# A change to a kernel

A Trainium2 kernel in raw Bass. Each change is traced through the code before it is run; then its result is given, and at the end why.

## The inputs

From the reference program:

~~~python
D_MODEL = 1024
BATCH = 1
SEQ = 256
DEPTH = 2
MLA_HEADS = 8
MLA_Q_LORA = 256
MLA_KV_LORA = 128
MLA_NOPE = 64
MLA_ROPE = 32
MLA_V = 64
MLA_WIDTH = MLA_HEADS * MLA_V
DIFF_HEADS = 4
DIFF_HEAD_DIM = 64
DIFF_WIDTH = DIFF_HEADS * 2 * DIFF_HEAD_DIM
DIFF_ROT = DIFF_HEAD_DIM // 4
ROPE_THETA = 500000.0
Q_BLOCK = 128
DEEPNORM_ALPHA = (2 * DEPTH) ** 0.25
DEEPNORM_BETA = (8 * DEPTH) ** -0.25
LN_EPS = 1e-5
RMS_EPS = 1e-6
IN_SPLITS = (MLA_Q_LORA, MLA_KV_LORA, MLA_ROPE, MLA_WIDTH,
             DIFF_WIDTH, DIFF_WIDTH, DIFF_WIDTH, DIFF_WIDTH, 2 * D_MODEL)
IN_COLS = sum(IN_SPLITS)
GRID_W = 64
CTX_LEN = 256
N_MIXERS = 2
N_HEADS = 16
N_KV_HEADS = 4
HEAD_DIM = 64
GROUP = N_HEADS // N_KV_HEADS
Q_WIDTH = N_HEADS * HEAD_DIM
KV_WIDTH = N_KV_HEADS * HEAD_DIM
WINDOW = 128
BLOCK = 128
SPAN = BLOCK + 2 * WINDOW
ROPE_BASE = 10000.0
AXIS_DIM = HEAD_DIM // 2
FOURIER_GROUPS = 4
FOURIER_GROUP_CH = D_MODEL // FOURIER_GROUPS
D_FF = 2816
N_MOD = 9
NEG_INF = -1e30
def setup_inputs(seed=0):
    out = dict(first_inputs(seed))
    for name, value in second_inputs(seed + 1).items():
        if name != "x":
            out[name + "_2"] = value
    return out
def setup_inputs(seed=0):
    import zlib
    import numpy as np
    out = dict(_drawn_inputs(seed))
    spreads = {}
    factors = {'g_q': 8.0,
     'w_q_up': 3.138,
     'g_kv': 8.0,
     'w_kv_up': 2.707,
     'diff_lambda': 3.002,
     'g_diff': 8.0,
     'w_branch_a': 2.687,
     'b_merge': 8.0,
     'mod_b_2': 4.091,
     'attn_bqkv_2': 8.0,
     'attn_sink_2': 8.0}
    for name, (base, spread) in spreads.items():
        noise = np.random.default_rng([zlib.crc32(name.encode()), seed]).standard_normal(out[name].shape)
        drawn = base * np.exp(spread * noise) if base else spread * noise
        out[name] = __import__('jax').numpy.asarray(drawn.astype(out[name].dtype))
    for name, factor in factors.items():
        out[name] = (out[name] * factor).astype(out[name].dtype)
    return out
~~~

## The kernel

This version passes the check below. Parts that the changes do not touch are left out, as marked.

~~~python
import math
from contextlib import ExitStack, contextmanager
import numpy as np
import concourse.bass as bass
from concourse import mybir
F32 = mybir.dt.float32
F32R = mybir.dt.float32r
ACT = mybir.ActivationFunctionType
ALU = mybir.AluOpType
AX = mybir.AxisListType
P = 128
TOK = 256
NT = TOK // P
D = 1024
KD = D // P
LAYERS = 2
Q_LORA, KV_LORA, ROPE = 256, 128, 32
HEADS, NOPE, DV = 8, 64, 64
QK = NOPE + ROPE
DHEADS, DD = 4, 64
DROT = DD // 4
LOW = Q_LORA + KV_LORA + ROPE
WIDE = 4608
GATE_A, Q_D, K_D, V_D, GATE_B, GATES = 0, 512, 1024, 1536, 2048, 2560
IN_COLS = LOW + WIDE
MLA_SCALE = 1.0 / math.sqrt(QK)
DIFF_SCALE = 1.0 / math.sqrt(DD)
DEEPNORM = (2 * LAYERS) ** 0.25
LN_EPS, RMS_EPS, DIFF_EPS = 1e-5, 1e-6, 1e-5
AH, AKV, AD = 16, 4, 64
# ... lines 31 to 34 left out
FF = 2816
FC = 256
N_FC = FF // FC
KF = FF // P
N_MOD = 9
MOD_COLS = N_MOD * KD
# ... lines 41 to 44 left out
PIECE = 1024
LOAD = 2 * PIECE
RAW_PIECES = 2 * RAW_SLOTS
SPLIT_SLOTS = 4
LEAD = SPLIT_SLOTS - 1
MOD_RING = 2
ACC = ["acc0", "acc1", "acc2", "acc3"]
# ... lines 52 to 57 stand in the diff
        self.value, self.steps = {}, {}
    def next(self, name, n=1):
        self.value[name] = self.value.get(name, 0) + n
        self.steps[name] = self.steps.get(name, 0) + n
        return self.value[name]
    def now(self, name):
        return self.value.get(name, 0)
    @contextmanager
    def loop(self, eng, times, per):
        before, steps = dict(self.value), dict(self.steps)
# ... lines 68 to 76 left out
def program(nc, a, out, blocks=2):
    with ExitStack() as ctx:
        scope = [ctx]
        def sb(name, shape, dt=F32):
            return scope[0].enter_context(nc.sbuf_tensor(name, shape, dt))
        def sem(name):
            return ctx.enter_context(nc.semaphore(name))
        bank = {b: ctx.enter_context(nc.psum_tensor(b, [P, 512], F32)) for b in BANKS}
        raw = sb("raw", [P, RAW_SLOTS, LOAD])
        w_hi = sb("w_hi", [P, SPLIT_SLOTS, PIECE], F32R)
        w_lo = sb("w_lo", [P, SPLIT_SLOTS, PIECE], F32R)
        x = sb("x", [P, NT, D])
        xT_hi = sb("xT_hi", [P, KD, TOK], F32R)
        xT_lo = sb("xT_lo", [P, KD, TOK], F32R)
# ... lines 91 to 100 left out
        mod_ctx = sb("mod_ctx", [P, MOD_COLS])
# ... lines 102 to 107 left out
        gains = sb("gains", [P, 4])
        free = sb("free", [P, len(BANKS) + 3])
        neg_mean = sb("neg_mean", [P, NT])
        x_sum = sb("x_sum", [P, NT, 2])
# ... lines 112 to 115 left out
        turned = sb("turned", [P, 2, 512])
# ... lines 117 to 124 left out
        low = sb("low", [P, NT, LOW])
# ... lines 126 to 130 left out
        cT_hi = sb("cT_hi", [P, 3, TOK], F32R)
        cT_lo = sb("cT_lo", [P, 3, TOK], F32R)
        lam_sum = sb("lam_sum", [P, LAYERS * 2])
        low_sq = sb("low_sq", [P, 4])
# ... lines 135 to 139 left out
        diff_sq = sb("diff_sq", [P, DHEADS * NT])
# ... lines 141 to 144 left out
        probs = work[:, 0:2048].rearrange("p (s n) -> p s n", s=4)
        probsT = work[:, 2048:3072].rearrange("p (s k q) -> p s k q", s=2, k=NT)
        lam_rows = work[:, 0:LAYERS * 4 * DD]
# ... lines 148 to 159 stand in the diff
        scope[0] = ffn_scope
        hT_hi = sb("hT_hi", [P, KF, TOK], F32R)
        hT_lo = sb("hT_lo", [P, KF, TOK], F32R)
# ... lines 163 to 182 left out
        spectrum = sb("spectrum", [P, NT, FGROUPS, 2 * FCH])
# ... lines 184 to 189 stand in the diff
        full = {b: sem(b + "_full") for b in BANKS}
        moved = {b: sem(b + "_moved") for b in BANKS}
# ... lines 192 to 194 left out
        piece_done = sem("piece_done")
# ... lines 196 to 202 left out
        x_ready = sem("x_ready")
# ... lines 204 to 210 left out
        low_std = sem("low_std")
# ... lines 212 to 222 left out
        diff_var = sem("diff_var")
# ... lines 224 to 229 stand in the diff
        lam_exp = sem("lam_exp")
# ... lines 231 to 305 left out
                def down(at):
                    load(two(D), w_down[l, j, :, at, :])
# ... lines 308 to 381 left out
        def _(pe):
            c = Counts()
            piece_at, turn_at = [0], [0]
            def piece():
                pe.wait_ge(lo_ready, c.next("piece") + RAW_PIECES)
                piece_at[0] += 1
                return (piece_at[0] - 1) % SPLIT_SLOTS
# ... lines 389 to 391 left out
            def landed(*names):
                for b in names:
                    pe.wait_ge(moved[b], c.now(b) + 1)
# ... lines 395 to 400 stand in the diff
                return nc.tensor.matmul(dst, xl, wh, start=False, stop=stop)
# ... lines 402 to 408 stand in the diff
                            m = nc.tensor.transpose(dst[:, k * TOK + t * P:k * TOK + t * P + P],
# ... lines 410 to 442 left out
            m.then_inc(full[b], 1)
# ... lines 444 to 451 stand in the diff
                project(ACC[0:2], 4, n=LOW, after=after)
# ... lines 453 to 531 left out
                for h in range(HEADS):
                    ready = c.now(SCORE[h % 2]) + 1
                    if h + 1 < HEADS:
                        scores(h + 1)
                    pe.wait_ge(moved[SCORE[h % 2]], ready)
                    turned_in[h] = turn_probs(probs[:, h % 4, :])
                    if h:
# ... lines 539 to 545 stand in the diff
                            m = nc.tensor.matmul(dst[:, t * TOK:t * TOK + TOK], qkdT[r, h, t * P:t * P + P],
                                                 qkdT[r, DHEADS + h, :], start=True, stop=True)
# ... lines 548 to 559 stand in the diff
                landed(*ACC[0:2])
                pe.wait_ge(y_ready, c.next("y"))
                after = turn(lambda t, k: wide[:, t, GATE_A + k * P:GATE_A + k * P + P] if k < 4
# ... lines 563 to 576 left out
            def ffn(after, mods, then=None):
# ... lines 578 to 598 left out
                last = turn_hidden(0)
# ... lines 600 to 618 stand in the diff
                return turn(lambda t, k: x[:, t, k * P:k * P + P])
# ... lines 620 to 622 left out
            def attention(after):
# ... lines 624 to 676 left out
                after = turn(lambda t, k: qkv[:, t, k * P:k * P + P])
                for n in range(2):
# ... lines 679 to 685 stand in the diff
# ... lines 686 to 691 left out
# ... lines 692 to 698 stand in the diff
# ... lines 699 to 705 left out
            after = ffn(turn_x(), True, turn_ctx_in)
# ... lines 707 to 713 left out
        def _(act):
# ... lines 715 to 726 left out
            def filled(b):
                act.wait_ge(full[b], c.next(b))
                return bank[b]
            def products(n):
                act.wait_ge(piece_done, c.next("piece", n) + SPLIT_SLOTS)
            def step(i):
                i.then_inc(act_step, 1)
                act.wait_ge(act_step, c.next("step"))
# ... lines 735 to 753 stand in the diff
                                 ACT.Copy).then_inc(moved[b], 1)
            b = next_turn()
# ... lines 756 to 762 left out
            def norm_root(x=x):
                for t in range(NT):
                    act.wait_ge(mean_ready, c.next("mean"))
                    step(nc.scalar.activation(squares[:, t, :], x[:, t, :], ACT.Square, bias=neg_mean[:, t:t + 1],
                                              accum_out=square_sum[:, t:t + 1]))
# ... lines 768 to 777 stand in the diff
                    for t in range(NT):
                        d = dst(t)
                        nc.scalar.activation(d, bank[banks[t]][:, 0:d.shape[-1]], ACT.Copy).then_inc(moved[banks[t]], 1)
# ... lines 781 to 784 left out
                for t in range(NT):
                    nc.scalar.activation(work[:, t * 512:t * 512 + Q_LORA], low[:, t, 0:Q_LORA], ACT.Square,
                                         accum_out=low_sq[:, t:t + 1])
                    m = nc.scalar.activation(work[:, t * 512 + Q_LORA:t * 512 + 384], low[:, t, Q_LORA:Q_LORA + KV_LORA], ACT.Square,
                                             accum_out=low_sq[:, 2 + t:3 + t])
                m.then_inc(low_sq_ready, 1)
                inverse_root(low_var, "low_var", low_inv[:], low_std)
                for n in range(4):
# ... lines 793 to 800 stand in the diff
                    for t in range(NT):
                        b = ACC[2 * half + t]
                        nc.scalar.activation(q_a[:, t, half * 384:half * 384 + 384], bank[b][:, 0:384], ACT.Copy).then_inc(moved[b], 1)
                split(4)
                products(4)
                for half in range(2):
                    for t in range(NT):
                        b = ACC[2 * half + t]
                        kv = bank[b][:].rearrange("p (h n) -> p h n", n=NOPE + DV)
                        nc.scalar.activation(k_a[:, t, 4 * half:4 * half + 4, 0:NOPE], kv[:, :, 0:NOPE], ACT.Copy).then_inc(kv_moved, 1)
                        nc.scalar.activation(v_a[:, t, half * 256:half * 256 + 256].rearrange("p (h n) -> p h n", n=DV),
# ... lines 812 to 818 stand in the diff
                for u in range(12):
                    b = next_turn()
                    if u % 2 == 0:
                        dst, width = (qkT[0:QK, 2 * u:2 * u + 2, :], QK) if u < 8 else (qkdT[:, 2 * (u - 8):2 * (u - 8) + 2, :], P)
# ... lines 823 to 829 stand in the diff
                                                 accum_out=row_sum[:, h, 2 * m_ + t:2 * m_ + t + 1])
                    m.then_inc(moved[b], 1)
                for h in range(HEADS):
# ... lines 833 to 846 stand in the diff
                        m = nc.scalar.activation(turned[:, h % 2, t * P:t * P + P], src[:, t * P:t * P + P], ACT.Square,
# ... lines 848 to 857 stand in the diff
                nc.scalar.preload_act_table(ACT.Sqrt)
# ... lines 859 to 868 stand in the diff
            def gate_rows():
                for n in range(2):
                    nc.scalar.activation(gate_row[:, n * 512:n * 512 + 512], filled(SCORE[n])[:], ACT.Copy).then_inc(moved[SCORE[n]], 1)
            def turn_modulated(mod, j):
# ... lines 873 to 880 stand in the diff
                    split(4)
                    products(4)
                    for t in range(NT):
                        nc.scalar.activation(silu_g[:, half, t, :], bank[ACC[2 * half + t]][:, FC:2 * FC], ACT.Silu).then_inc(silu_done, 1)
# ... lines 885 to 909 left out
            def attention():
# ... lines 911 to 922 left out
                def exps(h):
                    act.wait_ge(max_ready, c.next("max"))
                    for t in range(NT):
                        p = att_probs[:, h % 2, t, :]
                        nc.scalar.activation(p, p, ACT.Exp, bias=att_neg[:, h, t:t + 1], scale=ATT_SCALE, accum_out=att_sum[:, h, t:t + 1])
                    nc.scalar.activation(sink_exp[:, h, :], att_neg[:, h, :], ACT.Exp, bias=sink[:, h:h + 1]).then_inc(exps_ready, 1)
                exps(0)
                for h in range(AH):
                    if h + 1 < AH:
                        exps(h + 1)
                    for t in range(NT):
                        b = next_turn()
                        if t == 0:
                            nc.scalar.activation(att_probsT[:, h % 2, t, :, :].rearrange("p k q -> p (k q)"), filled(b)[:], ACT.Copy).then_inc(moved[b], 1)
# ... lines 937 to 942 stand in the diff
                c.next("piece", 24)
# ... lines 944 to 950 stand in the diff
                        if g % 2 == 0:
                            nc.scalar.activation(spectrum[:, t, g, :], filled(b)[:], ACT.Copy).then_inc(moved[b], 1)
# ... lines 953 to 955 left out
                turn_plain(xT_hi)
# ... lines 957 to 972 stand in the diff
# ... lines 973 to 977 left out
        def _(dve):
# ... lines 979 to 996 left out
            def step(i):
                i.then_inc(dve_step, 1)
                dve.wait_ge(dve_step, c.next("step"))
            def filled(b):
                dve.wait_ge(full[b], c.next(b))
                return bank[b]
            def products(n):
                dve.wait_ge(piece_done, c.next("piece", n) + SPLIT_SLOTS)
# ... lines 1005 to 1022 stand in the diff
                w = 2 * half
                r0 = rot[:, 0, 0:heads * w].rearrange("p (h n) -> p h n", h=heads)
# ... lines 1025 to 1045 left out
            for j in range(3):
                v = modb[:, :, (3 * j + 1) * KD:(3 * j + 2) * KD]
                m = nc.vector.tensor_scalar(v, v, 1.0, None, ALU.add)
# ... lines 1049 to 1055 stand in the diff
                for t in range(NT):
                    dve.wait_ge(mean_ready, c.next("mean"))
                    nc.vector.scalar_tensor_tensor(out=scratch(t), in0=x[:, t, :], scalar=neg_mean[:, t:t + 1], in1=ln_rows[:, 0, :],
                                                   op0=ALU.add, op1=ALU.mult)
                    dve.wait_ge(std_ready, c.next("std"))
                    step(nc.vector.reciprocal(inv_std[:, t, 1:2], inv_std[:, t, 0:1]))
                    nc.vector.scalar_tensor_tensor(out=x[:, t, :], in0=scratch(t), scalar=inv_std[:, t, 1:2], in1=ln_rows[:, 1, :],
                                                   op0=ALU.mult, op1=ALU.add).then_inc(ready, 1)
# ... lines 1064 to 1086 left out
            def mod_store(l, at, ctx_too):
                src = filled("score1")
                if ctx_too:
# ... lines 1090 to 1098 stand in the diff
                                         cols[:, bass.ds(l + G_KV, 1)], diff_gain[:, bass.ds(l, 1)])):
                    nc.vector.tensor_copy(gains[:, i:i + 1], src)
                split_and_mod(8, range(8), True)
                dve.wait_ge(low_sq_ready, c.next("low_sq"))
# ... lines 1103 to 1121 left out
                for n in range(4):
                    split_and_mod(4, range(2 * n, 2 * n + 2), True)
                    products(4)
                    for t in range(NT):
                        b = ACC[n % 2 * 2 + t]
                        nc.vector.tensor_tensor(wide[:, t, GATES + n * 512:GATES + n * 512 + 512], bank[b][:],
# ... lines 1128 to 1135 stand in the diff
                dve.wait_ge(moved["acc3"], c.next("acc3 moved", 6) + 1)
# ... lines 1137 to 1153 left out
                for u in range(12):
                    b = next_turn()
                    if u % 2:
                        dst, width = (qkT[0:QK, 2 * u:2 * u + 2, :], QK) if u < 8 else (qkdT[:, 2 * (u - 8):2 * (u - 8) + 2, :], P)
                        nc.vector.tensor_copy(dst.rearrange("p h n -> p (h n)"), filled(b)[0:width, :]).then_inc(moved[b], 1)
                    else:
                        c.next(b)
                scored = {}
# ... lines 1162 to 1168 stand in the diff
                    nc.vector.tensor_scalar(neg_max[:, h, 0:n], row_max[:, h, 0:n], -scale, None, ALU.mult).then_inc(max_ready, 1)
# ... lines 1170 to 1190 left out
                def gate_diff_values(h):
                    dve.wait_ge(diff_sq_ready, c.next("diff_sq"))
                    src = filled(ACC[h % 2])
                    for t in range(NT):
# ... lines 1195 to 1206 stand in the diff
                    p0, p1 = (probs[:, h % 2 * 2 + i, :].rearrange("p (t k) -> p t k", t=NT) for i in range(2))
# ... lines 1208 to 1210 left out
                    for t in range(NT):
                        m = nc.vector.scalar_tensor_tensor(out=p0[:, t, :], in0=p1[:, t, :], scalar=row_inv[:, h, 2 + t:3 + t],
# ... lines 1213 to 1218 stand in the diff
                        gate_diff_values(h - 1)
                gate_diff_values(DHEADS - 1)
                nc.vector.tensor_scalar(diff_inv[:], diff_sq[:], 1.0 / (2 * DD), DIFF_EPS, ALU.mult, ALU.add).then_inc(diff_var, 1)
# ... lines 1222 to 1227 left out
                m.then_inc(y_ready, 1)
# ... lines 1229 to 1235 stand in the diff
                    products(4)
# ... lines 1237 to 1243 stand in the diff
                m.then_inc(merged_ready, 1)
                turn_plain(xT_hi, xT_lo)
# ... lines 1246 to 1266 stand in the diff
                    v = (3 * j + 2) * KD + k
                    m = nc.vector.tensor_scalar(gate_diag[:, k, :], ident[:], mod[:, v:v + 1], factor, ALU.mult, ALU.mult)
                m.then_inc(diag_ready, 1)
# ... lines 1270 to 1289 stand in the diff
            def ffn(x, ready, mod, j, mods=None, rows=32, then=False):
# ... lines 1291 to 1323 left out
                split(KF - 8 - (LEAD if ready is None else 0))
# ... lines 1325 to 1332 stand in the diff
                for n in range(3):
# ... lines 1334 to 1382 left out
                def maxima(h):
                    for t in range(NT):
                        b = SCORE[t]
                        nc.vector.tensor_tensor_reduce(out=att_probs[:, h % 2, t, :], in0=filled(b)[:], in1=band[:, t, :], scale=1.0,
                                                       scalar=-3.0e38, op0=ALU.add, op1=ALU.max, accum_out=att_max[:, h, t:t + 1]).then_inc(moved[b], 1)
                    dve.wait_ge(moved[SCORE[1]], c.now(SCORE[1]) + 1)
                    nc.vector.tensor_scalar(att_neg[:, h, :], att_max[:, h, :], -ATT_SCALE, neg_sink[:, h:h + 1], ALU.mult, ALU.min).then_inc(max_ready, 1)
# ... lines 1390 to 1410 left out
                scale_values(AH - 1)
# ... lines 1412 to 1424 stand in the diff
                        m = nc.vector.tensor_scalar(xmT[:, k, :], src[:, i * TOK:i * TOK + TOK], lat[:, 4 * KD + k:4 * KD + k + 1],
# ... lines 1426 to 1428 left out
                for t in range(NT):
                    for g in range(FGROUPS):
                        b = ACC[g]
                        if g % 2:
                            nc.vector.tensor_copy(spectrum[:, t, g, :], filled(b)[:]).then_inc(moved[b], 1)
                        else:
                            c.next(b)
# ... lines 1436 to 1443 stand in the diff
            ffn(x, x_ready, mod_lat[:, 0, :], 0, mods=(0, 2), then=True)
# ... lines 1445 to 1459 left out
    at = np.arange(TOK)
# ... lines 1461 to 1491 left out
~~~

## The check

Each version is built for the chip and then run in the instruction-level simulator with its race detector on. The run must end, and the outputs must be finite and agree with the reference within bounds. A version can fail by a data race, a semaphore race, a deadlock, NaN or inf, wrong values, a read of memory that it has not written, or a refusal by the build. The simulator fills memory that was never written with NaN and refuses most reads of bytes that still belong to an earlier tile.

## Change 1, to the kernel above

~~~diff
--- before.py
+++ after.py
@@ -52,6 +52,7 @@
 TURN = ["turn0", "turn1"]
 SCORE = ["score0", "score1"]
 BANKS = ACC + TURN + SCORE
+DIFF_BANKS = [SCORE, ACC[2:]]
 C_LAT, C_CTX, G_Q, G_KV, G_DIFF, N_SMALL = 0, KD, 2 * KD, 2 * KD + 4, 2 * KD + 6, 2 * KD + 8
 class Counts:
     def __init__(self):
@@ -148,12 +149,13 @@
         lam_prod = work[:, 512:512 + LAYERS * 2 * DD].rearrange("p (a d) -> p a d", d=DD)
         modb_rows = work[0:MOD_COLS, 1024:1024 + LAYERS * P].rearrange("p (l n) -> p l n", l=LAYERS)
         small_rows = work[0:N_SMALL, 1536:1536 + P]
-        rot = turned[:, :, 0:HEADS * ROPE]
+        rot = turned[:, 0:2, 0:HEADS * ROPE]
         gate_bias = qkT[:, 0:HEADS, :].rearrange("p h n -> p (h n)")
         second = ExitStack()
         scope[0] = second
         ctx_x = sb("ctx_x", [P, NT, D])
         gate_row = sb("gate_row", [P, D])
+        turned_more = sb("turned_more", [P, 2, 512])
         gate_diag = sb("gate_diag", [P, KD, P])
         gated = sb("gated", [P, NT, D])
         ffn_scope = second.enter_context(ExitStack())
@@ -184,6 +186,7 @@
         dft_ch = sb("dft_ch", [P, 2, 2 * FCH])
         dft_tok = sb("dft_tok", [P, NT, 2 * TOK])
         second.close()
+        places = [turned[:, 0, :], turned[:, 1, :], turned_more[:, 0, :], turned_more[:, 1, :]]
         k_twice = gated[:].rearrange("p c (t h n) -> p c t h n", t=NT, h=AKV)
         att_probs = att_work[:, 0:2048].rearrange("p (s t n) -> p s t n", s=2, t=NT)
         att_probsT = att_work[:, 2048:4096].rearrange("p (s t k q) -> p s t k q", s=2, t=NT, k=4)
@@ -224,6 +227,7 @@
         diff_std = sem("diff_std")
         y_ready = sem("y_ready")
         merged_ready = sem("merged_ready")
+        half_done = sem("half_done")
         mean_ready = sem("mean_ready")
         std_ready = sem("std_ready")
         lam_ready = sem("lam_ready")
@@ -395,6 +399,8 @@
             def next_turn():
                 turn_at[0] += 1
                 return TURN[(turn_at[0] - 1) % 2]
+            def turn_bank(g):
+                return next_turn() if g < 2 else SCORE[g - 2]
             def product(dst, xh, xl, wh, wl, start, stop):
                 nc.tensor.matmul(dst, xh, wh, start=start, stop=False)
                 nc.tensor.matmul(dst, xh, wl, start=False, stop=False)
@@ -402,7 +408,7 @@
             def turn(src):
                 after = []
                 for g in range(4):
-                    b = next_turn()
+                    b = turn_bank(g)
                     dst = take(b)
                     for k in range(2):
                         for t in range(NT):
@@ -444,8 +450,8 @@
             b = next_turn()
             m = nc.tensor.transpose(take(b)[:, 0:N_SMALL], small_rows, ident[0:N_SMALL, 0:N_SMALL])
             m.then_inc(full[b], 1)
-            per = {"piece": 64, "x": 2, "turn0": 19, "turn1": 19, "acc0": 16, "acc1": 16, "acc2": 10, "acc3": 10,
-                   "score0": 8, "score1": 14, "mod": 48, "low": 1, "q": 1, "k": 1, "rot": 1, "probs": DHEADS, "y": 1, "merged": 1}
+            per = {"piece": 64, "x": 2, "turn0": 16, "turn1": 16, "acc0": 16, "acc1": 16, "acc2": 12, "acc3": 12,
+                   "score0": 9, "score1": 15, "mod": 48, "low": 1, "q": 1, "k": 1, "rot": 1, "probs": DHEADS, "y": 1, "merged": 1}
             with c.loop(pe, LAYERS, per):
                 pe.wait_ge(x_ready, c.next("x", 2))
                 after = turn(lambda t, k: x[:, t, k * P:k * P + P])
@@ -539,7 +545,7 @@
                         head_values(h - 1)
                 def diff_scores(h):
                     for m_ in range(2):
-                        b = SCORE[m_]
+                        b = DIFF_BANKS[h % 2][m_]
                         dst = take(b)
                         r = slice(m_ * DD, m_ * DD + DD)
                         for t in range(NT):
@@ -548,12 +554,13 @@
                         m.then_inc(full[b], 1)
                 diff_scores(0)
                 head_values(HEADS - 1)
+                diff_scores(1)
                 diff_values = lambda h: values(h, turned_in[h], lambda kt: wide[:, kt, V_D + h * P:V_D + h * P + P], P)
                 for h in range(DHEADS):
-                    if h + 1 < DHEADS:
-                        diff_scores(h + 1)
                     pe.wait_ge(diff_probs, c.next("probs"))
                     turned_in[h] = turn_probs(probs[:, h % 2 * 2, :])
+                    if h + 2 < DHEADS:
+                        diff_scores(h + 2)
                     if h:
                         diff_values(h - 1)
                 diff_values(DHEADS - 1)
@@ -600,19 +607,28 @@
                 last_at = c.now(last) + 1
                 landed(*(b for b in TURN if b != last))
                 dst = [take(b) for b in ACC]
-                for k in range(KF):
+                def down(k, s, n):
+                    for t in range(NT):
+                        m = product(dst[2 * n + t][:], hT_hi[:, k, t * P:t * P + P], hT_lo[:, k, t * P:t * P + P],
+                                    w_hi[:, s, n * 512:n * 512 + 512], w_lo[:, s, n * 512:n * 512 + 512], k == 0, k == KF - 1)
+                    return m
+                for k in range(KF - 2):
                     if k == 4 and then:
                         after = then()
-                    if k == KF - 2:
-                        pe.wait_ge(moved[last], last_at)
                     if mods and k == KF // 2:
                         mod_sum(False)
                     s = piece()
-                    for t in range(NT):
-                        for n in range(2):
-                            m = product(dst[2 * n + t][:], hT_hi[:, k, t * P:t * P + P], hT_lo[:, k, t * P:t * P + P],
-                                        w_hi[:, s, n * 512:n * 512 + 512], w_lo[:, s, n * 512:n * 512 + 512], k == 0, k == KF - 1)
-                    m.then_inc(piece_done, 1)
+                    down(k, s, 0)
+                    down(k, s, 1).then_inc(piece_done, 1)
+                pe.wait_ge(moved[last], last_at)
+                slots = [piece(), piece()]
+                for n in range(2):
+                    for k, s in zip((KF - 2, KF - 1), slots):
+                        m = down(k, s, n)
+                        if n:
+                            m.then_inc(piece_done, 1)
+                    if n == 0:
+                        m.then_inc(half_done, 1)
                 return after
             def turn_x():
                 pe.wait_ge(x_ready, c.next("x", 2))
@@ -679,7 +695,7 @@
                     project(ACC[2 * n:2 * n + 2], 4, after=after if n == 0 else None)
             def fourier():
                 turn_x()
-                landed(*TURN)
+                landed(*TURN, *SCORE)
                 pe.wait_ge(dft_in, 32)
                 for t in range(NT):
                     for g in range(FGROUPS):
@@ -692,7 +708,7 @@
                 landed(*ACC)
                 after = []
                 for g in range(FGROUPS):
-                    b = next_turn()
+                    b = turn_bank(g)
                     dst = take(b)
                     for j in range(2):
                         for t in range(NT):
@@ -735,19 +751,21 @@
             def next_turn():
                 turn_at[0] += 1
                 return TURN[(turn_at[0] - 1) % 2]
+            def turn_bank(g):
+                return next_turn() if g < 2 else SCORE[g - 2]
             def turn_plain(hi, groups=range(4)):
                 for g in groups:
-                    src = filled(next_turn())
+                    src = filled(turn_bank(g))
                     nc.scalar.activation(hi[:, 2 * g:2 * g + 2, :].rearrange("p k n -> p (k n)"), src[:],
                                          ACT.Copy).then_inc(turn_hi, 1)
-            def turn_by_feature(slot, scales):
-                src = filled(next_turn())
+            def turn_by_feature(g, scales, place):
+                src = filled(turn_bank(g))
                 for i, (scale, shift) in enumerate(scales):
                     at = slice(i * TOK, i * TOK + TOK)
                     if shift is None:
-                        m = nc.scalar.activation(turned[:, slot, at], src[:, at], ACT.Copy, scale=scale)
+                        m = nc.scalar.activation(place[:, at], src[:, at], ACT.Copy, scale=scale)
                     else:
-                        m = nc.scalar.activation(turned[:, slot, at], src[:, at], ACT.Identity, bias=shift, scale=scale)
+                        m = nc.scalar.activation(place[:, at], src[:, at], ACT.Identity, bias=shift, scale=scale)
                 m.then_inc(turn_scaled, 1)
             b = next_turn()
             nc.scalar.activation(modb[:].rearrange("p l v -> p (l v)"), filled(b)[:, 0:LAYERS * MOD_COLS],
@@ -768,10 +786,11 @@
                     nc.scalar.activation(inv_std[:, t, 0:1], square_sum[:, t:t + 1], ACT.Sqrt, bias=eps[:], scale=1.0 / D).then_inc(std_ready, 1)
             split(LEAD)
             per = {"split": 64, "raw0": 8, "raw1": 8, "raw2": 8, "raw3": 8, "piece": 64, "step": NT,
-                   "turn0": 19, "turn1": 19, "acc0": 6, "acc1": 6, "acc3 moved": 10,
+                   "turn0": 16, "turn1": 16, "score0": 9, "score1": 15, "acc0": 6, "acc1": 6, "acc2": 2, "acc3": 2, "acc3 moved": 12,
                    "low_var": 1, "max": HEADS + DHEADS, "diff_var": 1, "mean": NT}
             with c.loop(act, LAYERS, per):
                 turn_plain(xT_hi)
+                c.next("score1", 4)
                 def chunk(banks, dst):
                     split(4)
                     products(4)
@@ -793,8 +812,8 @@
                     chunk(ACC[n % 2 * 2:n % 2 * 2 + 2], lambda t: wide[:, t, Q_D + 512 * n:Q_D + 512 * n + 512])
                 split(16)
                 c.next("piece", 16)
-                turn_by_feature(0, [(gains[:, k:k + 1], None) for k in range(2)])
-                turn_by_feature(1, [(gains[:, 2:3], None)])
+                turn_by_feature(0, [(gains[:, k:k + 1], None) for k in range(2)], places[0])
+                turn_by_feature(1, [(gains[:, 2:3], None)], places[1])
                 split(4)
                 products(4)
                 for half in range(2):
@@ -812,7 +831,7 @@
                                              kv[:, :, NOPE:NOPE + DV], ACT.Copy).then_inc(moved[b], 1)
                 nc.scalar.preload_act_table(ACT.Silu)
                 act.wait_ge(moved["acc3"], c.next("acc3 moved", 6) + 1)
-                c.next("acc3 moved", 3)
+                c.next("acc3 moved", 5)
                 nc.scalar.activation(wide[:, :, GATE_A:GATE_A + 512], wide[:, :, GATE_A:GATE_A + 512], ACT.Silu)
                 nc.scalar.activation(wide[:, :, GATE_B:GATE_B + 512], wide[:, :, GATE_B:GATE_B + 512], ACT.Silu).then_inc(silu_ready, 1)
                 nc.scalar.preload_act_table(ACT.Exp)
@@ -823,7 +842,8 @@
                         nc.scalar.activation(dst.rearrange("p h n -> p (h n)"), filled(b)[0:width, :], ACT.Copy).then_inc(moved[b], 1)
                     else:
                         c.next(b)
-                def exps(b, p, rows, h, m_, scale):
+                def exps(b, p, h, m_, scale):
+                    c.next(b)
                     for t in range(NT):
                         m = nc.scalar.activation(p[:, t * TOK:t * TOK + TOK], bank[b][:, t * TOK:t * TOK + TOK], ACT.Exp,
                                                  bias=neg_max[:, h, 2 * m_ + t:2 * m_ + t + 1], scale=scale,
@@ -833,14 +853,14 @@
                     c.next(ACC[h % 2])
                     c.next(next_turn())
                     act.wait_ge(max_ready, c.next("max"))
-                    exps(SCORE[h % 2], probs[:, h % 4, :], None, h, 0, MLA_SCALE)
+                    exps(SCORE[h % 2], probs[:, h % 4, :], h, 0, MLA_SCALE)
                     gate = wide[:, :, GATES + h * 256:GATES + h * 256 + 256]
                     m = nc.scalar.activation(gate, gate, ACT.Tanh, scale=0.5)
                 m.then_inc(gates_ready, 1)
                 def diff_exps(h):
                     act.wait_ge(max_ready, c.next("max"))
                     for m_ in range(2):
-                        exps(SCORE[m_], probs[:, h % 2 * 2 + m_, :], None, h, m_, DIFF_SCALE)
+                        exps(DIFF_BANKS[h % 2][m_], probs[:, h % 2 * 2 + m_, :], h, m_, DIFF_SCALE)
                 def diff_squares(h):
                     src = filled(ACC[h % 2])
                     for t in range(NT):
@@ -848,10 +868,11 @@
                                                  accum_out=diff_sq[:, NT * h + t:NT * h + t + 1])
                     m.then_inc(diff_sq_ready, 1)
                 diff_exps(0)
+                diff_exps(1)
                 for h in range(DHEADS):
-                    if h + 1 < DHEADS:
-                        diff_exps(h + 1)
                     c.next(next_turn())
+                    if h + 2 < DHEADS:
+                        diff_exps(h + 2)
                     if h:
                         diff_squares(h - 1)
                 diff_squares(DHEADS - 1)
@@ -859,10 +880,11 @@
                 inverse_root(diff_var, "diff_var", diff_inv[:], diff_std)
                 turn_plain(xT_hi, range(2))
                 for g in range(2):
-                    turn_by_feature(g, [(gains[:, 3:4], None)] * 2)
+                    turn_by_feature(2 + g, [(gains[:, 3:4], None)] * 2, places[g])
                 split(8)
                 c.next("piece", 8)
                 turn_plain(xT_hi)
+                c.next("score1", 2)
                 split(8)
                 c.next("piece", 8)
                 norm_root()
@@ -873,8 +895,8 @@
                 act.wait_ge(moved["score1"], c.now("score1") + 1)
                 scale, shift = (3 * j + 1) * KD, 3 * j * KD
                 for g in range(4):
-                    turn_by_feature(g % 2, [(mod[:, scale + k:scale + k + 1], mod[:, shift + k:shift + k + 1])
-                                            for k in (2 * g, 2 * g + 1)])
+                    turn_by_feature(g, [(mod[:, scale + k:scale + k + 1], mod[:, shift + k:shift + k + 1])
+                                            for k in (2 * g, 2 * g + 1)], places[g])
             def ffn(src, mods, then=None, last=False):
                 nc.scalar.preload_act_table(ACT.Silu)
                 def chunk(half):
@@ -937,6 +959,8 @@
                         else:
                             c.next(b)
                     c.next(ACC[h % 2])
+                for b in SCORE:
+                    c.next(b, AH)
                 nc.scalar.preload_act_table(ACT.Sqrt)
                 turn_plain(xT_hi)
                 split(8)
@@ -944,7 +968,7 @@
                 norm_root()
             def fourier():
                 for g in range(4):
-                    c.next(next_turn())
+                    c.next(turn_bank(g))
                 for t in range(NT):
                     for g in range(FGROUPS):
                         b = ACC[g]
@@ -957,16 +981,10 @@
                 split(8)
                 c.next("piece", 8)
                 norm_root()
-            c.next("score0", LAYERS * 8)
-            c.next("score1", LAYERS * 14)
             turn_modulated(mod_lat[:, 0, :], 0)
             ffn(x, True, (mod_ctx, 0))
             ffn(ctx_x, True, (mod_lat[:, 0, :], 1))
-            after = {b: c.now(b) + 1 + AH for b in SCORE}
             attention()
-            for b in SCORE:
-                c.next(b, AH)
-                assert c.now(b) == after[b]
             turn_modulated(mod_lat[:, 0, :], 2)
             ffn(x, True)
             turn_modulated(mod_lat[:, 1, :], 0)
@@ -1005,18 +1023,20 @@
             def next_turn():
                 turn_at[0] += 1
                 return TURN[(turn_at[0] - 1) % 2]
+            def turn_bank(g):
+                return next_turn() if g < 2 else SCORE[g - 2]
             def turn_plain(hi, lo, groups=range(4)):
                 for g in groups:
-                    b = next_turn()
+                    b = turn_bank(g)
                     c.next(b)
                     dve.wait_ge(turn_hi, c.next("hi"))
                     sl = lambda r: r[:, 2 * g:2 * g + 2, :].rearrange("p k n -> p (k n)")
                     nc.vector.tensor_tensor(sl(lo), bank[b][:], sl(hi).bitcast(F32), ALU.subtract).then_inc(moved[b], 1)
-            def turn_scaled_group(slot, hi, lo):
-                b = next_turn()
+            def turn_scaled_group(g, hi, lo, place):
+                b = turn_bank(g)
                 c.next(b)
                 dve.wait_ge(turn_scaled, c.next("scaled"))
-                src = turned[:, slot, 0:hi.shape[-1]]
+                src = place[:, 0:hi.shape[-1]]
                 step(nc.vector.tensor_copy(hi, src))
                 nc.vector.tensor_tensor(lo, src, hi.bitcast(F32), ALU.subtract).then_inc(moved[b], 1)
             def rotate(src, heads, cos, sin, half):
@@ -1049,7 +1069,7 @@
             step(nc.vector.tensor_tensor(diff_gain[:], cols[:, G_DIFF:G_DIFF + LAYERS], lam_const[:, LAYERS:2 * LAYERS], ALU.mult))
             def layer_norm(update, scratch, x=x, ready=x_ready, rows=32):
                 for t in range(NT):
-                    update(t)
+                    update(t, 1)
                     nc.vector.scalar_tensor_tensor(out=neg_mean[:, t:t + 1], in0=x_sum[:, t, 0:1], scalar=x_sum[:, t, 1:2],
                                                    in1=mean_factor[:], op0=ALU.add, op1=ALU.mult).then_inc(mean_ready, 1)
                 dve.wait_ge(ln_in, c.next("ln", rows))
@@ -1090,9 +1110,9 @@
                     nc.vector.tensor_tensor(mod_ctx[:, at], src[:, 4:8], modb[:, l, at], ALU.add)
                 nc.vector.tensor_tensor(mod_lat[:, l, at], src[:, 0:4], modb[:, l, at], ALU.add).then_inc(moved["score1"], 1)
             split(LEAD)
-            per = {"split": 64, "piece": 64, "step": 50, "mod": 48, "mod_ctx": 40, "mod_in0": 12, "mod_in1": 12, "turn0": 19, "turn1": 19, "score0": 8, "score1": 14, "acc0": 6, "acc1": 6,
-                   "hi": 10, "low_sq": 1, "low_std": 1, "acc3 moved": 10, "bias": 16, "silu": 1, "gates": 1,
-                   "diff_sq": DHEADS, "diff_std": 1, "mean": NT, "std": NT, "scaled": 4, "acc2 moved": 10, "ln": 32, "q": 1}
+            per = {"split": 64, "piece": 64, "step": 50, "mod": 48, "mod_ctx": 40, "mod_in0": 12, "mod_in1": 12, "turn0": 16, "turn1": 16, "score0": 9, "score1": 15, "acc0": 6, "acc1": 6, "acc2": 2, "acc3": 2,
+                   "hi": 10, "low_sq": 1, "low_std": 1, "acc3 moved": 12, "bias": 16, "silu": 1, "gates": 1,
+                   "diff_sq": DHEADS, "diff_std": 1, "mean": NT, "std": NT, "scaled": 4, "acc2 moved": 12, "ln": 32, "q": 1}
             with c.loop(dve, LAYERS, per) as l:
                 turn_plain(xT_hi, xT_lo)
                 for i, src in enumerate((cols[:, bass.ds(2 * l + G_Q, 1)], cols[:, bass.ds(2 * l + G_Q + 1, 1)],
@@ -1128,8 +1148,8 @@
                                                 gate_bias[:, n * 512:n * 512 + 512], ALU.add).then_inc(moved[b], 1)
                     if n == 1:
                         mod_store(*ctx_chunk(1))
-                turn_scaled_group(0, cT_hi[:, 0:2, :].rearrange("p k n -> p (k n)"), cT_lo[:, 0:2, :].rearrange("p k n -> p (k n)"))
-                turn_scaled_group(1, cT_hi[:, 2, :], cT_lo[:, 2, :])
+                turn_scaled_group(0, cT_hi[:, 0:2, :].rearrange("p k n -> p (k n)"), cT_lo[:, 0:2, :].rearrange("p k n -> p (k n)"), places[0])
+                turn_scaled_group(1, cT_hi[:, 2, :], cT_lo[:, 2, :], places[1])
                 split_and_mod(4, range(0, 4))
                 mod_store(*ctx_chunk(2))
                 split_and_mod(4, range(4, 8))
@@ -1162,7 +1182,7 @@
                 def maxima(h, banks, scale):
                     for i, b in enumerate(banks):
                         src = filled(b)
-                        scored[b, h] = c.now(b) + 1
+                        scored[b, h] = (c.next(b + " moved") if b in ACC else c.now(b)) + 1
                         m = nc.vector.reduce_max(row_max[:, h, 2 * i:2 * i + 2], src[:].rearrange("p (t k) -> p t k", t=NT), axis=AX.X)
                     step(m)
                     n = 2 * len(banks)
@@ -1195,12 +1215,13 @@
                         gate = wide[:, t, GATE_B + h * P:GATE_B + h * P + P]
                         m = nc.vector.tensor_tensor(gate, src[:, t * P:t * P + P], gate, ALU.mult)
                     m.then_inc(moved[ACC[h % 2]], 1)
-                maxima(0, SCORE, DIFF_SCALE)
+                c.next("acc2 moved", 7)
+                c.next("acc3 moved", 1)
+                maxima(0, DIFF_BANKS[0], DIFF_SCALE)
+                maxima(1, DIFF_BANKS[1], DIFF_SCALE)
                 dve.wait_ge(gates_ready, c.next("gates"))
                 for h in range(DHEADS):
-                    if h + 1 < DHEADS:
-                        maxima(h + 1, SCORE, DIFF_SCALE)
-                    for b in SCORE:
+                    for b in DIFF_BANKS[h % 2]:
                         dve.wait_ge(moved[b], scored[b, h])
                     step(nc.vector.reciprocal(row_inv[:, h, :], row_sum[:, h, :]))
                     step(nc.vector.tensor_scalar(row_inv[:, h, 2:4], row_inv[:, h, 2:4], neg_lam[:, bass.ds(l, 1)], None, ALU.mult))
@@ -1213,6 +1234,8 @@
                                                            in1=p0[:, t, :], op0=ALU.mult, op1=ALU.add)
                     m.then_inc(diff_probs, 1)
                     move_probs(h)
+                    if h + 2 < DHEADS:
+                        maxima(h + 2, DIFF_BANKS[h % 2], DIFF_SCALE)
                     gate = wide[:, :, GATES + h * 512:GATES + h * 512 + 512]
                     nc.vector.tensor_scalar(gate, gate, 0.5, 0.5, ALU.mult, ALU.add)
                     if h:
@@ -1229,7 +1252,7 @@
                 turn_plain(xT_hi, xT_lo, range(2))
                 for g in range(2):
                     sl = lambda r: r[:, 4 + 2 * g:6 + 2 * g, :].rearrange("p k n -> p (k n)")
-                    turn_scaled_group(g, sl(xT_hi), sl(xT_lo))
+                    turn_scaled_group(2 + g, sl(xT_hi), sl(xT_lo), places[g])
                 c.next("piece", 8)
                 for n in range(2):
                     split_and_mod(4, range(4 * n, 4 * n + 4), True)
@@ -1237,7 +1260,7 @@
                     for i, b in enumerate(ACC):
                         gate = wide[:, i % 2, GATES + i // 2 * D + n * 512:GATES + i // 2 * D + n * 512 + 512]
                         nc.vector.tensor_tensor(gate, bank[b][:], gate, ALU.mult).then_inc(moved[b], 1)
-                    dve.wait_ge(moved["acc3"], c.next("acc3 moved", 2 if n == 0 else 1) + 1)
+                    dve.wait_ge(moved["acc3"], c.next("acc3 moved") + 1)
                     for t in range(NT):
                         g1 = wide[:, t, GATES + n * 512:GATES + n * 512 + 512]
                         m = nc.vector.tensor_tensor(g1, g1, wide[:, t, GATES + D + n * 512:GATES + D + n * 512 + 512], ALU.add)
@@ -1246,21 +1269,24 @@
                 split_and_mod(4, range(0, 4), True)
                 mod_store(*ctx_chunk(3))
                 split_and_mod(4, range(4, 8), True)
-                products(8)
-                c.next("acc2 moved", 9)
-                def update(t):
-                    for n in range(2):
-                        xs = x[:, t, n * 512:n * 512 + 512]
-                        b = ACC[2 * n + t]
-                        nc.vector.scalar_tensor_tensor(out=xs, in0=xs, scalar=DEEPNORM, in1=bank[b][:], op0=ALU.mult, op1=ALU.add,
-                                                       accum_out=x_sum[:, t, n:n + 1]).then_inc(moved[b], 1)
-                    dve.wait_ge(moved[b], c.next(b + " moved") + 1)
+                c.next("acc2 moved", 2)
+                def update(t, n):
+                    xs = x[:, t, n * 512:n * 512 + 512]
+                    b = ACC[2 * n + t]
+                    nc.vector.scalar_tensor_tensor(out=xs, in0=xs, scalar=DEEPNORM, in1=bank[b][:], op0=ALU.mult, op1=ALU.add,
+                                                   accum_out=x_sum[:, t, n:n + 1]).then_inc(moved[b], 1)
+                    if n:
+                        dve.wait_ge(moved[b], c.next(b + " moved") + 1)
+                products(4)
+                update(0, 0)
+                update(1, 0)
+                products(4)
                 layer_norm(update, lambda t: wide[:, t, 0:D])
                 mod_store(*ctx_chunk(4))
             def turn_modulated():
                 for g in range(4):
                     sl = lambda r: r[:, 2 * g:2 * g + 2, :].rearrange("p k n -> p (k n)")
-                    turn_scaled_group(g % 2, sl(xT_hi), sl(xT_lo))
+                    turn_scaled_group(g, sl(xT_hi), sl(xT_lo), places[g])
             def gate_rows(mod, j, factor):
                 dve.wait_ge(moved["score1"], c.now("score1") + 1)
                 for k in range(KD):
@@ -1270,20 +1296,24 @@
                 for b in SCORE:
                     c.next(b)
                 c.value["gate"] = c.now("score1") + 1
-            def post_norm(x, ready, rows=32):
+            def post_norm(first_half, second_half, x, ready, rows=32):
                 dve.wait_ge(moved["score1"], c.now("gate"))
-                def update(t):
-                    halves = [slice(0, 512), slice(512, D)]
-                    for n, at in enumerate(halves):
-                        b = ACC[2 * n + t]
-                        nc.vector.tensor_tensor(gated[:, t, at], bank[b][:], gate_row[:, at], ALU.mult).then_inc(moved[b], 1)
-                    for n, at in enumerate(halves):
-                        b = ACC[2 * n + t]
-                        dve.wait_ge(moved[b], c.next(b + " moved") + 1)
-                        m = nc.vector.scalar_tensor_tensor(out=x[:, t, at], in0=x[:, t, at], scalar=DEEPNORM, in1=gated[:, t, at],
-                                                           op0=ALU.mult, op1=ALU.add, accum_out=x_sum[:, t, n:n + 1])
-                    step(m)
-                layer_norm(update, lambda t: gated[:, t, :], x, ready, rows)
+                def gate(t, n):
+                    at, b = slice(n * 512, n * 512 + 512), ACC[2 * n + t]
+                    nc.vector.tensor_tensor(gated[:, t, at], bank[b][:], gate_row[:, at], ALU.mult).then_inc(moved[b], 1)
+                def add(t, n):
+                    at, b = slice(n * 512, n * 512 + 512), ACC[2 * n + t]
+                    dve.wait_ge(moved[b], c.next(b + " moved") + 1)
+                    return nc.vector.scalar_tensor_tensor(out=x[:, t, at], in0=x[:, t, at], scalar=DEEPNORM, in1=gated[:, t, at],
+                                                          op0=ALU.mult, op1=ALU.add, accum_out=x_sum[:, t, n:n + 1])
+                first_half()
+                for step_of in (gate, add):
+                    for t in range(NT):
+                        step_of(t, 0)
+                second_half()
+                for t in range(NT):
+                    gate(t, 1)
+                layer_norm(lambda t, n: step(add(t, n)), lambda t: gated[:, t, :], x, ready, rows)
             def acc_uses(first, last):
                 for i, b in enumerate(ACC):
                     c.next(b + " moved", first if i < 2 else last)
@@ -1325,8 +1355,7 @@
                 if mods:
                     mod_store(mods[0], slice(3 * KD * mods[1] + 20, 3 * KD * mods[1] + 24), False)
                 c.next("piece", 4 * N_FC)
-                products(KF)
-                post_norm(x, ready or x_ready, rows)
+                post_norm(lambda: dve.wait_ge(half_done, c.next("half")), lambda: products(KF), x, ready or x_ready, rows)
             def attention():
                 gate_rows(mod_lat[:, 0, :], 1, 1.0)
                 dve.wait_ge(att_in, 32)
@@ -1412,13 +1441,12 @@
                 acc_uses(AH // 2, 0)
                 turn_plain(xT_hi, xT_lo)
                 split(8)
-                products(8)
-                post_norm(x, x_ready)
+                post_norm(lambda: products(4), lambda: products(4), x, x_ready)
             def fourier():
                 lat = mod_lat[:, 1, :]
                 dve.wait_ge(moved["score1"], c.now("score1") + 1)
                 for g in range(4):
-                    b = next_turn()
+                    b = turn_bank(g)
                     src = filled(b)
                     for i in range(2):
                         k = 2 * g + i
@@ -1436,8 +1464,7 @@
                 acc_uses(2, 2)
                 turn_plain(xT_hi, xT_lo)
                 split(8)
-                products(8)
-                post_norm(x, x_ready)
+                post_norm(lambda: products(4), lambda: products(4), x, x_ready)
             for b in ACC[0:2]:
                 c.next(b + " moved", LAYERS * 16)
             turn_modulated()
~~~

### Trace

**Step 1, the hunks in order.**
- A new list `DIFF_BANKS = [SCORE, ACC[2:]]` is added.
- `rot` becomes `turned[:, 0:2, ...]`; `turned_more` [P,2,512] F32 (4 KiB per partition) joins the second scope; `places` and the semaphore `half_done` are new.
- PE: `turn_bank(g)` sends turn groups 2 and 3 to SCORE. `per` changes for turn, score and acc2/acc3. `diff_scores` alternates banks and runs two heads ahead. The FFN tail splits by output half. `landed(*TURN, *SCORE)` appears in `fourier`.
- ACT: the same turn banks, `place` in place of `slot`, counters for SCORE/acc2/acc3, `diff_exps` two ahead, and the late SCORE catch-up counts removed.
- DVE: the same, plus "moved" counters for acc2/acc3, `maxima` two ahead, and half-wise `update` and `post_norm`.

**Step 2, loop counts on PE.** Do the new `per` numbers match the uses?
- TURN, each bank: three full turns (x, y, merged) drop from 2 to 1, so 19-3=16.
- score0: 4 MLA heads, 2 diff heads (h=0,2) and 3 turns give 9. score1: the same 9 plus 6 modulation sums gives 15.
- acc2/acc3: 10 plus diff heads 1 and 3 gives 12.

All agree with the new dictionary.

**Step 3, the order of score1 counts on ACT.** `filled` waits for `full[b]` to reach at least the engine's own count, so counts must follow PE's order.
- The x turn takes 1, then `c.next("score1", 4)` gives 5, MLA 9, diff 11.
- The y turn (`turn_by_feature(2 + g, ...)`, g=1) waits for 12 and the merged turn for 13. `c.next("score1", 2)` then ends at 15.

DVE prints `mod_store(*ctx_chunk(3))` after the merged `turn_plain`, and `ctx_chunk(4)` after `layer_norm`, which is the same 4-then-2 split. PE's own modulation sums in the layer stand in lines left out, so their place against the merged turn cannot be confirmed there. ACT and DVE agree with one another.

**Step 4, acc2/acc3 "moved" counts on DVE.** `moved` carries one initial credit, hence the `+ 1`.
- acc2: `c.next("acc2 moved", 7)` reaches 7. `maxima(1)` makes it 8 (wait 9) and `maxima(3)` 9 (wait 10). `c.next("acc2 moved", 2)` covers two merge uses, giving 11, and `update(0, 1)` 12. This equals `per`.
- acc3: 6 at the q wait, plus 1 gives 7; diff gives 8 and 9; merge 10 and 11; `update(1, 1)` 12.

ACT's "acc3 moved" skip grows from 3 to 5 and its `per` from 10 to 12, the same +2. Its full counts come from `c.next(b)` inside `exps`: two for each of acc2 and acc3, as in DVE's `filled(b)`. The counts close.

**Step 5, can the diff pipeline deadlock?**
- PE: scores(0), head_values(7), scores(1); then, per head, wait `diff_probs`, turn_probs(h), scores(h+2), values(h-1).
- DVE: maxima(0), maxima(1); per head, wait moved, softmax, `diff_probs`, move_probs(h), maxima(h+2), gate values of h-1.
- ACT: exps(0), exps(1); per head, exps(h+2), squares(h-1).

Trip h=0: DVE releases probs 0, PE turns them, and DVE moves them. PE takes SCORE once exps(0) has moved it, and maxima(2) then releases exps(2). Trip h=1: banks acc2/acc3, with scores(3) after exps(1). PE issues diff_values(0) after scores(3), ACT squares(0) follows exps(3), and DVE's gate_diff_values(0) follows maxima(3). Trip h=3 issues no further scores. No engine waits on something placed behind its own wait.

**Step 6, probability slots.** Does the earlier `diff_exps(1)` overwrite slots 2 and 3 while MLA heads 6 and 7 are still read? `turned_in[h] = turn_probs(probs[:, h % 4, :])` for h=7 precedes `diff_scores(0)` on PE, and so `diff_scores(1)`. The Trainium skill's TensorE page says matmuls start and complete in program order, so `full` on acc3 implies those transposes finished. `diff_exps(2)` rewrites slots 0 and 1. Its scores follow turn_probs(0) on PE, and its `max_ready` follows DVE's reads of p0 and p1. Both readers are covered.

**Step 7, acc2/acc3 as score banks.** Could a projection still own them? `take(b)` waits on `moved`; the seventh use is the kv-up projection, moved by ACT. MLA and diff values use `ACC[h % 2]`, only acc0 and acc1. ACT reads acc2 after `max_ready`, which follows DVE's `step(m)`, so the two readers do not meet in the bank.

**Step 8, scratch places.** ACT writes `places[g]`; DVE reads it and then increments `moved[b]`.
- In `turn_modulated`, places 0 and 1 pair with the two TURN banks, in either order, and places 2 and 3 with the SCORE banks, so the next write by a `turn_modulated` follows PE's `take(b)`.
- The y turn pairs SCORE with `places[0]` and `places[1]`. The next layer's low-rank turn pairs those places with TURN instead. Is that a write-after-read hole? PE took SCORE for the merged turn in between, which waited on DVE's `moved`. PE's later `full[TURN]` therefore carries the order to ACT.
- `turned_more` is written by `turn_by_feature` over both TOK halves (512 columns) before DVE reads it. It is touched only after the layer loop.

The SBUF total cannot be formed from the printed lines.

**Step 9, next_turn parity.** Each full turn now draws two TURN names instead of four, even either way, on all three engines. `turn_plain(..., range(2))` draws two and `2 + g` none, matching PE's `turn`.

**Step 10, the FFN tail.** PE takes two slots, does n=0 for k=20 and 21 (`half_done`), then n=1 with `piece_done`. Four slots exist and both pieces are split `LEAD` ahead, so neither needs the other's `piece_done`. The last n=0 matmul completes after all earlier ones, so DVE's `gate(t, 0)` reads finished acc0 and acc1 while PE writes acc2 and acc3, different banks. The hT wait `moved[last]` still precedes k=20. `c.next("half")` counts one per FFN, and `products(KF)` still runs before `gate(t, 1)`.

**Step 11, half-wise norms.** `add(t, 0)` waits on its own gate's `moved`. `step(add(t, 1))` completes later on the same engine, which the Trainium skill's PSUM page calls a strict FIFO queue, so `x_sum[:, t, 0:1]` stands before `neg_mean`. The attention projection uses `ACC[2 * n:2 * n + 2]` with 4 pieces per n, so `products(4)` covers acc0 and acc1. For the layer's output and for `fourier`, that projection is left out. In `post_norm` the accumulator counters still advance once per bank.

**Step 12, SCORE in the second half.** ACT leaves the loop with score1 at 30, so `turn_modulated` waits for 31, all moved. `c.next(b, AH)` now precedes attention's `turn_plain`, as the 16 score uses precede the turn. Fourier counts `turn_bank(g)` on ACT and reads `filled(b)` on DVE; PE's `landed` adds SCORE, covering the moved groups. The ordering of FFN gate rows against `then()` on ACT lies in omitted lines.

**Step 13, weighing.** No printed line yields a fault. The riskiest new access is the turn into score1 among modulation sums; `take(b)` and ACT's 4-then-2 counts close it as far as shown. The forecast is that the version passes, with the unseen modulation order (a deadlock or wrong values) as the leading alternative.

Verdict before the run: it passes the check (chance of passing: 77 in 100).

### Result

The version passed the check.

## Why change 1 passed

A near version failed with a data race:

~~~text
PsumBankConflict: PSUM bank conflict (core 0): Activation READ(score1) and the earlier PE WRITE(score1) both use PSUM bank 7, partitions 0-31, and nothing orders them: the earlier instruction is PE instruction #773 and engine Activation is only synchronized with PE instructions through #769.
Prior Instruction I-2955 :  PE Matmult out=[dt.float32@score1_set+384:[[512, 128], [1, 128]]] in=[dt.float32@ident_set:[[128, 128], [1, 128]], dt.float32@wide_set+7040:[[9216, 128], [1, 128]]] start_tensor_calc=True stop_tensor_calc=True is_transpose=True tile_size=(128, 128) tile_position=(0, 0)  update:S[score1_full]++1
[cut]
~~~

From that version to this one (the hunks that bear on the fault; 10 others are left out):

~~~diff
--- before.py
+++ after.py
@@ -786,8 +787,9 @@
             split(LEAD)
             per = {"split": 64, "raw0": 8, "raw1": 8, "raw2": 8, "raw3": 8, "piece": 64, "step": NT,
-                   "turn0": 16, "turn1": 16, "score0": 9, "score1": 9, "acc0": 6, "acc1": 6, "acc2": 2, "acc3": 2, "acc3 moved": 12,
+                   "turn0": 16, "turn1": 16, "score0": 9, "score1": 15, "acc0": 6, "acc1": 6, "acc2": 2, "acc3": 2, "acc3 moved": 12,
                    "low_var": 1, "max": HEADS + DHEADS, "diff_var": 1, "mean": NT}
             with c.loop(act, LAYERS, per):
                 turn_plain(xT_hi)
+                c.next("score1", 4)
                 def chunk(banks, dst):
                     split(4)
@@ -879,8 +881,9 @@
                 turn_plain(xT_hi, range(2))
                 for g in range(2):
-                    turn_by_feature(2 + g, [(gains[:, 3:4], None)] * 2)
+                    turn_by_feature(2 + g, [(gains[:, 3:4], None)] * 2, places[g])
                 split(8)
                 c.next("piece", 8)
                 turn_plain(xT_hi)
+                c.next("score1", 2)
                 split(8)
                 c.next("piece", 8)
@@ -979,5 +982,4 @@
                 c.next("piece", 8)
                 norm_root()
-            c.next("score1", LAYERS * 6)
             turn_modulated(mod_lat[:, 0, :], 0)
             ffn(x, True, (mod_ctx, 0))
~~~

The place most likely to break is ACT's read of `score1` in the y turn. `filled` only waits for `full[b]` to reach ACT's own count, so that count must include every earlier PE increment of `full[b]`, even those for uses that ACT never reads. `score1` also carries six modulation sums per layer. `c.next("score1", 4)`, `c.next("score1", 2)` and `"score1": 15` count them where they fall.

ACT therefore reaches 1+4+4+2 = 11 before the y turn and waits for 12, then for 13 at the merged turn.

The near version had `"score1": 9` and skipped the sums until `c.next("score1", LAYERS * 6)` after the loop. Its y turn waited for 1+4+2+1 = 8, already met by earlier uses. The message fits: the PE write is a transpose of `wide_set+7040`. With 4608 columns per token tile this is t=1, column 2432 = GATE_B+384, the last transpose of y group 3, into `score1` at +384. ACT was ordered only through #769, likely the last transpose of group 2, four instructions before #773.

The deciding rule is in the code: a threshold wait orders a read after a write only if its number cannot be met before that write completes. The PSUM page adds that the same bank and quadrant used by two engines at once raises `PSUM_COLLISION`.

On a chip. No chip run of this version is shown, and a pass in the simulator leaves that open.

The trace in hindsight. The forecast was right. Step 3 decided it, by running ACT's `score1` count as 1, 5, 9, 11, then waits for 12 and 13; these recount correctly. 

Step 3 says that PE's own modulation sums stand in left-out lines, and only `mod_store` calls 1 to 4 are printed on DVE; the pass settles that doubt as far as the simulator sees. Step 7 rests on `take(b)`, whose lines are left out, and its seventh use of acc2 needs a GATE_A projection that is not printed. Step 8's SBUF total could not be formed, and the build accepted it. Step 12's doubt about gate rows against `then()` is likewise settled for this run.

To carry over. When a PSUM bank gains a new reader, count on that engine every earlier increment of the bank's semaphore, including those for uses it never reads, at their place in the loop; a correct total added after the loop leaves the waits inside it too low.
